# A change to a kernel

A Trainium2 kernel in Tile for eight cores. Each change is traced through the code before it is run; then its result is given, and at the end why.

## The inputs

From the reference program:

~~~python
D_MODEL = 1024
BATCH = 1
SEQ = 256
DEPTH = 1
CHUNK = 64
NORM_EPS = 1e-6
SSM_D_INNER = 2 * D_MODEL
SSM_HEAD_DIM = 64
SSM_HEADS = SSM_D_INNER // SSM_HEAD_DIM
SSM_GROUPS = 4
SSM_STATE = 128
SSM_CONV = 4
SSM_XBC = SSM_D_INNER + 2 * SSM_GROUPS * SSM_STATE
ATT_HEADS = 16
ATT_HEAD_DIM = 64
ATT_WIDTH = ATT_HEADS * ATT_HEAD_DIM
KV_LATENT = 256
IDX_HEADS = 8
IDX_HEAD_DIM = 64
TOPK_MAX = 256
Q_BLOCK = 128
MOE_GROUPS = 4
MOE_EXPERTS = 8
MOE_TOPK = 2
MOE_FF = 256
N_BRANCHES = 2
IN_SIZES = (SSM_D_INNER, SSM_XBC, SSM_HEADS, ATT_WIDTH, KV_LATENT,
            IDX_HEADS * IDX_HEAD_DIM, IDX_HEAD_DIM, IDX_HEADS, N_BRANCHES * D_MODEL)
IN_TOTAL = 9064
kernel_name = "hybrid_ssd_dsa_hmoe_block"
~~~

The reference program's inputs, by name, type and shape, before any split over the cores:

~~~text
x: bfloat16 [1, 256, 1024]
norm_mix_g: bfloat16 [1, 1024]
w_in: bfloat16 [1, 1024, 9064]
conv_w: bfloat16 [1, 4, 3072]
conv_b: bfloat16 [1, 3072]
dt_bias: bfloat16 [1, 32]
a_log: bfloat16 [1, 32]
d_skip: bfloat16 [1, 32]
ssm_norm_g: bfloat16 [1, 2048]
kv_norm_g: bfloat16 [1, 256]
w_uk: bfloat16 [1, 16, 256, 64]
w_uv: bfloat16 [1, 16, 256, 64]
gate_b: bfloat16 [1, 2, 1024]
w_branch_ssm: bfloat16 [1, 2048, 1024]
w_branch_att: bfloat16 [1, 1024, 1024]
w_out: bfloat16 [1, 1024, 1024]
norm_ffn_g: bfloat16 [1, 1024]
w_group: bfloat16 [1, 1024, 4]
b_group: bfloat16 [1, 4]
w_router: bfloat16 [1, 4, 1024, 8]
b_router: bfloat16 [1, 4, 8]
w_e1: bfloat16 [1, 4, 8, 1024, 256]
w_e3: bfloat16 [1, 4, 8, 1024, 256]
w_e2: bfloat16 [1, 4, 8, 256, 1024]
norm_final_g: bfloat16 [1024]
~~~

## The kernel

This version passes the check below. Parts that the changes do not touch are left out, as marked.

~~~python
import numpy as np
import concourse.bass as bass
from concourse import mybir
BF = mybir.dt.bfloat16
F32 = mybir.dt.float32
F16 = mybir.dt.float16
A = mybir.AluOpType
ACT = mybir.ActivationFunctionType
AX = mybir.AxisListType
EPS = 1e-6
CORES = ("core_a", "core_b", "hbm")
O_Z, O_XS, O_B, O_C, O_DT, O_Q = 0, 2048, 4096, 4608, 5120, 5152
O_CKV, O_QI, O_KI, O_WI, O_G0, O_G1 = 6176, 6432, 6944, 7008, 7016, 8040
def input_shard_spec():
    return {
        "w_branch_ssm": (None, None, CORES),
        "w_branch_att": (None, None, CORES),
        "w_out": (None, None, CORES),
        "w_uk": (None, CORES, None, None),
        "w_uv": (None, CORES, None, None),
        "a_log": (None, CORES),
        "d_skip": (None, CORES),
# ... lines 23 to 31 left out
def _tables():
    f = np.float32
    ident = np.eye(128, dtype=f)
    p = np.arange(128)
    sumhead = (p[:, None] % 32 == np.arange(32)[None, :]).astype(f)
    iota = np.broadcast_to(np.arange(64, dtype=f)[None, :], (128, 64))
    t1 = np.concatenate([ident, sumhead, iota, np.ones((128, 128), f)], 1)
    t2 = np.zeros((8, 128, 19), f)
    vis = np.zeros((8, 32, 256), f)
    own = np.zeros((8, 128, 32), np.float16)
    k = np.arange(256)
    for c in range(8):
        for hh in range(2):
# ... lines 45 to 53 left out
        for i in range(16):
            own[c, 16 * c + i, i] = 1
    sel = np.zeros((4, 4, 128), f)
    for h in range(4):
        sel[h, h] = 1
    h16 = np.float16
# ... lines 60 to 62 left out
    t0 = p[:, None]
    dist = np.concatenate([np.abs(t0 - np.arange(128)[None]), np.abs(t0 + 128 - k[None])], 1).astype(h16)
    rps = (p[:, None] % 16 == np.arange(32)[None, :]).astype(h16)
    t3 = np.concatenate([np.eye(128, dtype=h16), tri, maskx, dist, rps, np.ones((128, 128), h16)], 1)
    return t1, t2, vis, own, sel, t3
def kernel(tc, ins, outs):
    nc = tc.nc
    out = outs[0]
    t1, t2, vis_t, own_t, sel_t, t3 = _tables()
    d_t1 = nc.inline_tensor(t1, "c_t1")
    d_t2 = nc.inline_tensor(t2, "c_t2")
    d_vis = nc.inline_tensor(vis_t, "c_vis")
    d_own = nc.inline_tensor(own_t, "c_own")
    d_sel = nc.inline_tensor(sel_t, "c_sel")
    d_t3 = nc.inline_tensor(t3, "c_t3")
    with tc.sbuf_pool(name="sb", bufs=1) as sb, tc.psum_pool(name="ps", bufs=8) as pp:
        def T(shape, dt, name, tag=None):
            return sb.tile(shape, dt, name=name, tag=tag or name)
        def P(name="ps", shape=(128, 512), dt=F32):
            return pp.tile(list(shape), dt, name=name, tag="ps")
        pid = nc.sync.partition_id()
        pida = nc.scalar.partition_id()
# ... lines 85 to 87 left out
        wA = T([128, 8, 128], BF, "wA", "wA2")
        wB = T([128, 8, 68], BF, "wB")
        w_in = ins["w_in"][0]
        def win(dst, off, n, stride):
            nc.sync.dma_start(
                out=dst, in_=w_in[:, bass.ds(pid * stride + off, n)].rearrange("(k p) c -> p k c", p=128))
        nc.gpsimd.memset(wA[:, :, 64:96], 0.0)
        ident = T([128, 352], F32, "tab1")
        nc.scalar.dma_start(out=ident[:], in_=d_t1[:, :])
        win(wA[:, :, 0:64], O_QI, 64, 64)
        win(wA[:, :, 64:65], O_WI, 1, 1)
        win(wA[:, :, 96:112], O_CKV, 16, 16)
        win(wA[:, :, 112:128], O_CKV + 128, 16, 16)
        nc.sync.dma_start(out=wB[:, :, 0:64], in_=w_in[:, O_KI:O_KI + 64].rearrange("(k p) c -> p k c", p=128))
        win(wB[:, :, 64:68], O_DT, 4, 4)
        gm = T([128, 8], BF, "gm")
        nc.scalar.dma_start(out=gm[:], in_=ins["norm_mix_g"][0].rearrange("(k p) -> p k", p=128))
        tab2 = T([128, 19], F32, "tab2")
        nc.scalar.dma_start(out=tab2[:], in_=d_t2[bass.ds(pida, 1), :, :].rearrange("o p f -> (o p) f"))
        cwx = T([128, 2, 4], BF, "cwx")
        cwb = T([128, 2, 4], BF, "cwb")
        cbr = T([1, 512], BF, "cbr")
        gq = nc.scalar
        gidx = pida // 2
        conv_w, conv_b = ins["conv_w"][0], ins["conv_b"]
        for kk in range(4):
            gq.dma_start(out=cwx[:, :, kk], in_=conv_w[kk, bass.ds(pida * 256, 256)].rearrange("(p j) -> p j", j=2))
            for b in range(2):
                gq.dma_start(out=cwb[:, b, kk:kk + 1],
                             in_=conv_w[kk, bass.ds(gidx * 128 + 2048 + 512 * b, 128)].rearrange("(p o) -> p o", o=1))
        gq.dma_start(out=cbr[:, 0:256], in_=conv_b[:, bass.ds(pida * 256, 256)])
        for b in range(2):
            gq.dma_start(out=cbr[:, 256 + 128 * b:384 + 128 * b], in_=conv_b[:, bass.ds(gidx * 128 + 2048 + 512 * b, 128)])
        dtb = T([128, 2], BF, "dtb")
        gq.dma_start(out=dtb[64:68, 0:1], in_=ins["dt_bias"][0].rearrange("(p o) -> p o", o=1))
        gq.dma_start(out=dtb[64:68, 1:2], in_=ins["a_log"][0].rearrange("(p o) -> p o", o=1))
        sel = T([128, 4, 128], F32, "sel")
        gq.dma_start(out=sel[64:68, :, :], in_=d_sel[:, :, :])
        wBC = T([128, 8, 256], BF, "wBC", "wBC4")
        wXS = T([128, 8, 256], BF, "wXS", "wXS4")
        wZ = T([128, 8, 256], BF, "wZ")
        wQ = T([128, 8, 128], BF, "wQ", "wQ2")
        wG = T([128, 8, 256], BF, "wG")
# ... lines 131 to 134 left out
        vis = T([32, 256], F32, "vis")
        nc.sync.dma_start(out=vis[:], in_=d_vis[bass.ds(pid, 1), :, :].rearrange("o p f -> (o p) f"))
        tab3 = T([128, 1184], F16, "tab3")
        nc.sync.dma_start(out=tab3[:], in_=d_t3[:, :])
        wuk = T([128, 2, 2, 64], BF, "wuk")
        wuv = T([128, 2, 2, 64], BF, "wuv")
        for h in range(2):
            nc.sync.dma_start(out=wuk[:, :, h, :], in_=ins["w_uk"][0, h].rearrange("(j p) d -> p j d", p=128))
            nc.sync.dma_start(out=wuv[:, :, h, :], in_=ins["w_uv"][0, h].rearrange("(j p) d -> p j d", p=128))
        win(wQ[:], O_Q, 128, 128)
        win(wZ[:], O_Z, 256, 256)
        gkv = T([128, 2], BF, "gkv")
        gq.dma_start(out=gkv[:], in_=ins["kv_norm_g"][0].rearrange("(j p) -> p j", p=128))
        dsk = T([128, 1], BF, "dsk")
        for h in range(4):
            gq.dma_start(out=dsk[32 * h:32 * h + 32, 0:1], in_=ins["d_skip"][0:1, h:h + 1].broadcast_to([32, 1]))
        ngs = T([128, 2], BF, "ngs")
        gq.dma_start(out=ngs[:], in_=ins["ssm_norm_g"][0].rearrange("(p j) -> p j", j=2))
        gb = T([128, 2], BF, "gb")
        gq.dma_start(out=gb[:], in_=ins["gate_b"][0].rearrange("j p -> p j"))
        win(wG[:, :, 0:128], O_G0, 128, 128)
        win(wG[:, :, 128:256], O_G1, 128, 128)
        xo = T([128, 2, 128], BF, "xo")
        nc.sync.dma_start(out=xo[:], in_=ins["x"][0][:, bass.ds(pid * 128, 128)].rearrange("(j p) c -> p j c", p=128))
        wbs = T([128, 8, 256], BF, "wbs")
        nc.sync.dma_start(out=wbs[:], in_=ins["w_branch_ssm"][0].rearrange("(r p j) c -> p r (j c)", r=8, j=2))
        wba = T([128, 8, 128], BF, "wba")
        nc.sync.dma_start(out=wba[:], in_=ins["w_branch_att"][0].rearrange("(r p) c -> p r c", p=128))
        wo = T([128, 8, 128], BF, "wo")
        nc.sync.dma_start(out=wo[:], in_=ins["w_out"][0].rearrange("(r p) c -> p r c", p=128))
        wr = T([128, 36], BF, "wr")
        gq.dma_start(out=wr[:, 0:4], in_=ins["w_group"][0])
        gq.dma_start(out=wr[:, 4:36].rearrange("p (g e) -> p g e", g=4), in_=ins["w_router"][0].rearrange("g p e -> p g e"))
        gfo = T([128, 1], BF, "gfo")
        gq.dma_start(out=gfo[:], in_=ins["norm_ffn_g"][0, bass.ds(pida * 128, 128)].rearrange("(p o) -> p o", o=1))
        gff = T([128, 8], BF, "gff")
        gq.dma_start(out=gff[:], in_=ins["norm_ffn_g"][0].rearrange("(k p) -> p k", p=128))
        rb = T([128, 36], BF, "rb")
        gq.dma_start(out=rb[:, 0:4], in_=ins["b_group"][0:1, :].broadcast_to([128, 4]))
        gq.dma_start(out=rb[:, 4:36], in_=ins["b_router"][0:1].rearrange("o g e -> o (g e)").broadcast_to([128, 32]))
        own = T([128, 32], F16, "own")
        nc.sync.dma_start(out=own[:], in_=d_own[bass.ds(pid, 1), :, :].rearrange("o p f -> (o p) f"))
        gfin = T([64, 1024], BF, "gfin")
        nc.sync.dma_start(out=gfin[:], in_=ins["norm_final_g"].rearrange("(o f) -> o f", o=1).broadcast_to([64, 1024]))
        we = T([128, 4, 8, 512], BF, "we")
        w2 = T([128, 4, 2, 1024], BF, "w2")
        for e in range(4):
            nc.sync.dma_start(out=we[:, e, :, 0:256], in_=ins["w_e1"][0, 0, e].rearrange("(k p) f -> p k f", p=128))
            nc.sync.dma_start(out=we[:, e, :, 256:512], in_=ins["w_e3"][0, 0, e].rearrange("(k p) f -> p k f", p=128))
        for e in range(4):
            nc.sync.dma_start(out=w2[:, e], in_=ins["w_e2"][0, 0, e].rearrange("(k p) f -> p k f", p=128))
        identf = ident[:, 0:128]
        sumhead = ident[:, 128:160]
        iota = ident[:, 160:224]
        onesf = ident[:, 224:352]
        id16, tri, maskx = tab3[:, 0:128], tab3[:, 128:256], tab3[:, 256:640]
        dist, rps, ones16 = tab3[:, 640:1024], tab3[:, 1024:1056], tab3[:, 1056:1184]
        mh = T([128, 8], F32, "mh")
        nc.gpsimd.memset(mh[:], -0.5)
        e_c = T([128, 1], F32, "e_c")
# ... lines 195 to 199 left out
        yr = T([128, 8, 2, 256], F16, "yr")
        ar = T([128, 8, 256], F16, "ar")
        mr = T([128, 8, 256], F16, "mr")
        x1r = T([128, 8, 2, 128], F16, "x1r")
        lgr = T([128, 8, 80], F32, "lgr")
        por = T([128, 2, 1024], BF, "por")
        oall = T([128, 2, 1024], BF, "oall")
        with tc.collective(
# ... lines 208 to 210 left out
        ) as cc:
            S = list(cc.sems)
            def bc(sem, pairs, acquire, repeat=None, rearrange=None):
                inc = 0
                for dst, src in pairs:
                    kw = {"repeat": repeat} if repeat else {"rearrange": rearrange}
                    inc += cc.remote_dma_broadcast_einops(dst, src, remote_sem=sem, **kw)
                cc.wait_inc(sem, inc, acquire=[acquire])
# ... lines 219 to 228 left out
            nc.vector.tensor_scalar(hn[:, 0, :], xt[:, 0, :], rsx[:, 0:1], None, A.mult)
            nc.scalar.activation(hn[:, 1, :], xt[:, 1, :], ACT.Copy, scale=rsx[:, 1:2])
            gmf = T([128, 8], F32, "gmf")
            nc.gpsimd.tensor_copy(gmf[:], gm[:])
# ... lines 233 to 240 left out
            def proj(wtile, M, both, name):
                ps = P(name, (128, 256))
                n = 16 if both else 8
                i = 0
                for part in ([hi, lo] if both else [hi]):
                    for k in range(8):
                        nc.tensor.matmul(ps[0:M, :], lhsT=wtile(k), rhs=part[:, k, :], start=(i == 0), stop=(i == n - 1))
                        i += 1
                return ps
            psA = proj(lambda k: wA[:, k, :], 128, True, "psA")
            mA = T([128, 256], F32, "mA")
            nc.vector.tensor_copy(mA[0:65, :], psA[0:65, :])
# ... lines 253 to 256 left out
            psB = proj(lambda k: wB[:, k, :], 68, True, "psB")
# ... lines 258 to 304 left out
            cwf = T([128, 4, 4], F32, "cwf")
            nc.gpsimd.tensor_copy(cwf[:, 0:2, :], cwx[:])
            nc.gpsimd.tensor_copy(cwf[:, 2:4, :], cwb[:])
            dg = T([128, 4, 4, 128], BF, "dg")
            for c in range(4):
                for kk in range(4):
                    nc.gpsimd.tensor_scalar(dg[:, c, kk, :], identf, cwf[:, c, kk:kk + 1], None, A.mult)
            u = T([128, 4, 259], F16, "u")
            nc.gpsimd.memset(u[:, :, 0:3], 0.0)
            onesb = T([1, 256], BF, "onesb")
            nc.gpsimd.memset(onesb[:], 1.0)
            lhs = [lambda k: wXS[:, k, 0::2], lambda k: wXS[:, k, 1::2],
                   lambda k: wBC[:, k, 0:128], lambda k: wBC[:, k, 128:256]]
            bias = [cbr[:, 0:256:2], cbr[:, 1:256:2], cbr[:, 256:384], cbr[:, 384:512]]
            cv = T([128, 4, 256], F16, "cv")
            th = T([128, 6, 256], F16, "th")
            for c in (2, 3, 0, 1):
# ... lines 322 to 324 left out
                nc.tensor.matmul(pc[:], lhsT=bias[c], rhs=onesb[:], start=True, stop=False)
# ... lines 326 to 348 left out
            for s in range(2):
                for j in range(2):
                    nc.vector.tensor_tensor(
                        xd[:, s, j, :].rearrange("p (h q) -> p h q", h=4),
                        pxt[:, (s * 2 + j) * 128:(s * 2 + j + 1) * 128].rearrange("p (h q) -> p h q", h=4),
                        dct[:, 0, s, :].unsqueeze(2).broadcast_to([128, 4, 32]), A.mult)
            zy = T([128, 2, 2, 256], F32, "zy", "lo4")
            zs, yz = zy[:, 0], zy[:, 1]
            for j in range(2):
                ps = proj(lambda k: wZ[:, k, j::2], 128, False, "pz")
                nc.scalar.activation(th[:, 4 + j, :], ps[:], ACT.Tanh, scale=0.5)
                nc.vector.scalar_tensor_tensor(zs[:, j, :], th[:, 4 + j, :], 1.0, ps[:], A.add, A.mult)
            dskf = T([128, 3], F32, "dskf")
            nc.gpsimd.tensor_copy(dskf[:, 0:1], dsk[:])
            nc.gpsimd.tensor_copy(dskf[:, 1:3], ngs[:])
            yds = T([128, 2, 2, 256], F32, "yds", "xt4")
            yd, ysq = yds[:, 0], yds[:, 1]
            for j in range(2):
                py = P("py", (128, 256))
                for h in range(4):
                    nc.tensor.matmul(py[32 * h:32 * h + 32, :], lhsT=xd[:, 0, j, 32 * h:32 * h + 32], rhs=wd[:, h, 0:256],
                                     start=True, stop=False, tile_position=(0, 32 * h), skip_group_check=True)
                for h in range(4):
                    nc.tensor.matmul(py[32 * h:32 * h + 32, 128:256], lhsT=xd[:, 1, j, 32 * h:32 * h + 32],
                                     rhs=wd[:, h, 256:384], start=False, stop=True, tile_position=(0, 32 * h),
                                     skip_group_check=True)
                nc.vector.scalar_tensor_tensor(yd[:, j, :], cv[:, j, :], dskf[:, 0:1], py[:], A.mult, A.add)
# ... lines 376 to 392 left out
            nc.gpsimd.tensor_tensor(rsy[:], ssg[:], mh[:, 0:2], A.pow)
            def colbcast(rs, name):
                dgr = T([128, 2, 128], F32, name, "dgr")
                for t in range(2):
                    nc.vector.tensor_scalar(dgr[:, t, :], identf, rs[:, t:t + 1], None, A.mult)
                pb = P("pb", (128, 256))
                nc.tensor.matmul(pb[:], lhsT=onesf, rhs=dgr[:].rearrange("p t f -> p (t f)"), start=True, stop=True)
                return pb
            pb = colbcast(rsy, "dgy")
            y16 = T([128, 2, 256], F16, "y16")
            for j in range(2):
                nc.vector.scalar_tensor_tensor(y16[:, j, :], yz[:, j, :], dskf[:, 1 + j:2 + j], pb[:], A.mult, A.mult)
# ... lines 405 to 419 left out
            gkf = T([128, 2], F32, "gkf")
            nc.gpsimd.tensor_copy(gkf[:], gkv[:])
# ... lines 422 to 481 left out
            nc.gpsimd.tensor_scalar(gbf[:], gb[:], 0.5, None, A.mult)
# ... lines 483 to 494 left out
            gfof = T([128, 1], F32, "gfof")
            nc.gpsimd.tensor_copy(gfof[:], gfo[:])
            nc.gpsimd.tensor_scalar(wrf[:], wr[:], gfof[:, 0:1], None, A.mult)
            pbs = P("pbs", (128, 256))
            for r in range(8):
                for j in range(2):
                    nc.tensor.matmul(pbs[:], lhsT=wbs[:, r, j * 128:(j + 1) * 128], rhs=yr[:, r, j, :],
# ... lines 502 to 534 left out
            L = T([128, 2, 40], F32, "L")
# ... lines 536 to 616 left out
            gfff = T([128, 8], F32, "gfff")
            nc.gpsimd.tensor_copy(gfff[:], gff[:])
            idb = T([128, 128], BF, "idb")
            nc.gpsimd.tensor_copy(idb[:], identf)
            part = T([128, 2, 1024], BF, "part", "wXS4")
            def experts(rd):
# ... lines 623 to 649 left out
                GT = T([128, 2, 256], F16, "GT")
                hT = T([128, 2, 2, 128], BF, "hT")
                ob = T([128, 2, 1024], BF, "ob", "wBC4")
                for q in range(2):
                    ph = P("ph", (128, 512))
                    for k in range(8):
                        for e in range(2):
                            nc.tensor.matmul(ph[64 * e:64 * e + 64, :], lhsT=xs[:, k, (2 * q + e) * 64:(2 * q + e) * 64 + 64],
                                             rhs=we[:, 2 * q + e, k, :], start=(k == 0), stop=(k == 7),
                                             tile_position=(0, 64 * e), skip_group_check=True)
                    pgt = P("pgt", (128, 256), F16)
                    for j in range(2):
                        nc.tensor.transpose(pgt[:, j * 128:(j + 1) * 128],
                                            Sg[:, 4 * j + 2 * q:4 * j + 2 * q + 2, :].rearrange("p e s -> p (e s)"), id16)
                    nc.scalar.copy(GT[:, q, :], pgt[:])
                    tht = T([128, 256], F32, "tht%d" % q)
                    nc.scalar.activation(tht[:], ph[:, 0:256], ACT.Tanh, scale=0.5)
                    hs = T([128, 256], F32, "hs%d" % q)
                    nc.vector.scalar_tensor_tensor(hs[:], tht[:], 1.0, ph[:, 0:256], A.add, A.mult)
                    hid = T([128, 256], BF, "hid%d" % q)
                    nc.vector.tensor_tensor(hid[:], hs[:], ph[:, 256:512], A.mult)
# ... lines 671 to 685 left out
                for hf in range(2):
# ... lines 687 to 704 left out
            rpsb = T([128, 32], BF, "rpsb")
            nc.gpsimd.tensor_copy(rpsb[:], rps)
            pf = [P("pf", (64, 512)) for _ in range(2)]
            for hf in range(2):
                for j in range(2):
                    nc.tensor.matmul(pf[hf][32 * j:32 * j + 32, :], lhsT=own[:], rhs=x1r[:, 4 * hf:4 * hf + 4, j, :],
                                     start=True, stop=False, tile_position=(0, 32 * j), skip_group_check=True)
                for j in range(2):
                    nc.tensor.matmul(pf[hf][32 * j:32 * j + 32, :], lhsT=rpsb[:], rhs=por[:, j, hf * 512:(hf + 1) * 512],
                                     start=False, stop=True, tile_position=(0, 32 * j), skip_group_check=True)
            sf = T([64, 2], F32, "sf")
            for hf in range(2):
                nc.scalar.activation(junk[0:64, hf * 512:(hf + 1) * 512], pf[hf][:], ACT.Square, accum_out=sf[:, hf:hf + 1])
            sft = T([64, 1], F32, "sft")
            nc.vector.tensor_tensor(sft[:], sf[:, 0:1], sf[:, 1:2], A.add)
            nc.vector.tensor_scalar(sft[:], sft[:], 1.0 / 1024, EPS, A.mult, A.add)
            rsf = T([64, 1], F32, "rsf")
            nc.gpsimd.tensor_tensor(rsf[:], sft[:], mh[0:64, 0:1], A.pow)
            of = T([64, 1024], BF, "of")
            for hf in range(2):
                nc.vector.scalar_tensor_tensor(of[:, hf * 512:(hf + 1) * 512], pf[hf][:], rsf[:, 0:1],
                                               gfin[:, hf * 512:(hf + 1) * 512], A.mult, A.mult)
            bc(S[10], [(oall[:, 0, :], of[0:16, :]), (oall[:, 1, :], of[32:48, :])], oall[:], repeat="R p f -> S (R p) f")
            for j in range(2):
                nc.sync.dma_start(out=out[0, j * 128:(j + 1) * 128, :], in_=oall[:, j, :])
~~~

## The check

Each version is built for the chip and then run in the instruction-level simulator with its race detector on. The run must end, and the outputs must be finite and agree with the reference within bounds. A version can fail by a data race, a semaphore race, a deadlock, NaN or inf, wrong values, a read of memory that it has not written, or a refusal by the build. The simulator fills memory that was never written with NaN and refuses most reads of bytes that still belong to an earlier tile. Tile gives a tile its slot at its first write; tiles of one tag take their slots in the order in which the code first writes them, while other ready work may be reordered; a deadlock over slots is found when the kernel is built.

## Change 1, to the kernel above

~~~diff
--- before.py
+++ after.py
@@ -35,10 +35,10 @@
     p = np.arange(128)
     sumhead = (p[:, None] % 32 == np.arange(32)[None, :]).astype(f)
     iota = np.broadcast_to(np.arange(64, dtype=f)[None, :], (128, 64))
-    t1 = np.concatenate([ident, sumhead, iota, np.ones((128, 128), f)], 1)
+    t1 = np.concatenate([ident, sumhead, iota, np.ones((128, 128), f), (p[:, None] % 32 == p[None, :] % 32).astype(f)], 1)
     t2 = np.zeros((8, 128, 19), f)
     vis = np.zeros((8, 32, 256), f)
-    own = np.zeros((8, 128, 32), np.float16)
+    own = np.zeros((8, 128, 64), np.float16)
     k = np.arange(256)
     for c in range(8):
         for hh in range(2):
@@ -52,7 +52,7 @@
                 t = j * 128 + 16 * c + i
                 vis[c, j * 16 + i] = np.where(k < (t // 64 + 1) * 64, 0.0, -1e30)
         for i in range(16):
-            own[c, 16 * c + i, i] = 1
+            own[c, 16 * c + i, i] = own[c, 16 * c + i, 48 + i] = 1
     sel = np.zeros((4, 4, 128), f)
     for h in range(4):
         sel[h, h] = 1
@@ -62,7 +62,9 @@
     maskx = np.concatenate([mask, np.zeros((128, 128), h16), mask], 1)
     t0 = p[:, None]
     dist = np.concatenate([np.abs(t0 - np.arange(128)[None]), np.abs(t0 + 128 - k[None])], 1).astype(h16)
-    rps = (p[:, None] % 16 == np.arange(32)[None, :]).astype(h16)
+    r16 = (p[:, None] % 16 == np.arange(16)[None, :]).astype(h16)
+    z16 = np.zeros_like(r16)
+    rps = np.concatenate([r16, z16, z16, r16], 1)
     t3 = np.concatenate([np.eye(128, dtype=h16), tri, maskx, dist, rps, np.ones((128, 128), h16)], 1)
     return t1, t2, vis, own, sel, t3
 def kernel(tc, ins, outs):
@@ -92,7 +94,7 @@
             nc.sync.dma_start(
                 out=dst, in_=w_in[:, bass.ds(pid * stride + off, n)].rearrange("(k p) c -> p k c", p=128))
         nc.gpsimd.memset(wA[:, :, 64:96], 0.0)
-        ident = T([128, 352], F32, "tab1")
+        ident = T([128, 480], F32, "tab1")
         nc.scalar.dma_start(out=ident[:], in_=d_t1[:, :])
         win(wA[:, :, 0:64], O_QI, 64, 64)
         win(wA[:, :, 64:65], O_WI, 1, 1)
@@ -100,31 +102,28 @@
         win(wA[:, :, 112:128], O_CKV + 128, 16, 16)
         nc.sync.dma_start(out=wB[:, :, 0:64], in_=w_in[:, O_KI:O_KI + 64].rearrange("(k p) c -> p k c", p=128))
         win(wB[:, :, 64:68], O_DT, 4, 4)
-        gm = T([128, 8], BF, "gm")
-        nc.scalar.dma_start(out=gm[:], in_=ins["norm_mix_g"][0].rearrange("(k p) -> p k", p=128))
-        tab2 = T([128, 19], F32, "tab2")
-        nc.scalar.dma_start(out=tab2[:], in_=d_t2[bass.ds(pida, 1), :, :].rearrange("o p f -> (o p) f"))
-        cwx = T([128, 2, 4], BF, "cwx")
-        cwb = T([128, 2, 4], BF, "cwb")
-        cbr = T([1, 512], BF, "cbr")
-        gq = nc.scalar
-        gidx = pida // 2
-        conv_w, conv_b = ins["conv_w"][0], ins["conv_b"]
-        for kk in range(4):
-            gq.dma_start(out=cwx[:, :, kk], in_=conv_w[kk, bass.ds(pida * 256, 256)].rearrange("(p j) -> p j", j=2))
-            for b in range(2):
-                gq.dma_start(out=cwb[:, b, kk:kk + 1],
-                             in_=conv_w[kk, bass.ds(gidx * 128 + 2048 + 512 * b, 128)].rearrange("(p o) -> p o", o=1))
-        gq.dma_start(out=cbr[:, 0:256], in_=conv_b[:, bass.ds(pida * 256, 256)])
+        pidg = nc.gpsimd.partition_id()
+        prm = T([48, 128], BF, "prm")
+        nc.gpsimd.memset(prm[:], 0.0)
+        gq = nc.gpsimd
+        gidx = pidg // 2
+        conv_w, conv_b = ins["conv_w"][0], ins["conv_b"][0]
+        gq.dma_start(out=prm[0:8, :], in_=ins["norm_mix_g"][0].rearrange("(k p) -> k p", p=128))
         for b in range(2):
-            gq.dma_start(out=cbr[:, 256 + 128 * b:384 + 128 * b], in_=conv_b[:, bass.ds(gidx * 128 + 2048 + 512 * b, 128)])
+            gq.dma_start(out=prm[32 + 4 * b:36 + 4 * b, :], in_=conv_w[:, bass.ds(gidx * 128 + 2048 + 512 * b, 128)])
+            gq.dma_start(out=prm[42 + b:43 + b, :], in_=ins["conv_b"][:, bass.ds(gidx * 128 + 2048 + 512 * b, 128)])
+        gq.dma_start(out=prm[24:32, :].rearrange("(k j) p -> k j p", j=2), in_=conv_w[:, bass.ds(pidg * 256, 256)].rearrange("k (j p) -> k j p", j=2))
+        gq.dma_start(out=prm[40:42, :], in_=conv_b[bass.ds(pidg * 256, 256)].rearrange("(j p) -> j p", j=2))
+        gq.dma_start(out=prm[8:16, :], in_=ins["norm_ffn_g"][0].rearrange("(k p) -> k p", p=128))
+        gq.dma_start(out=prm[16:18, :], in_=ins["kv_norm_g"][0].rearrange("(k p) -> k p", p=128))
+        gq.dma_start(out=prm[18:20, :], in_=ins["gate_b"][0])
+        gq.dma_start(out=prm[20:22, :], in_=ins["ssm_norm_g"][0].rearrange("(j p) -> j p", j=2))
+        gq.dma_start(out=prm[22:23, :], in_=ins["norm_ffn_g"][:, bass.ds(pidg * 128, 128)])
         dtb = T([128, 2], BF, "dtb")
         gq.dma_start(out=dtb[64:68, 0:1], in_=ins["dt_bias"][0].rearrange("(p o) -> p o", o=1))
         gq.dma_start(out=dtb[64:68, 1:2], in_=ins["a_log"][0].rearrange("(p o) -> p o", o=1))
-        sel = T([128, 4, 128], F32, "sel")
-        gq.dma_start(out=sel[64:68, :, :], in_=d_sel[:, :, :])
+        wXS = T([128, 8, 256], BF, "wXS", "wXS4")
         wBC = T([128, 8, 256], BF, "wBC", "wBC4")
-        wXS = T([128, 8, 256], BF, "wXS", "wXS4")
         wZ = T([128, 8, 256], BF, "wZ")
         wQ = T([128, 8, 128], BF, "wQ", "wQ2")
         wG = T([128, 8, 256], BF, "wG")
@@ -134,61 +133,67 @@
         win(wXS[:], O_XS, 256, 256)
         vis = T([32, 256], F32, "vis")
         nc.sync.dma_start(out=vis[:], in_=d_vis[bass.ds(pid, 1), :, :].rearrange("o p f -> (o p) f"))
-        tab3 = T([128, 1184], F16, "tab3")
+        sel = T([128, 4, 128], F32, "sel")
+        nc.sync.dma_start(out=sel[64:68, :, :], in_=d_sel[:, :, :])
+        tab2 = T([128, 19], F32, "tab2")
+        nc.sync.dma_start(out=tab2[:], in_=d_t2[bass.ds(pid, 1), :, :].rearrange("o p f -> (o p) f"))
+        tab3 = T([128, 1216], F16, "tab3")
         nc.sync.dma_start(out=tab3[:], in_=d_t3[:, :])
+        late = []
+        def ld(o, i):
+            late.append(nc.sync.dma_start(out=o, in_=i))
+        def lwin(dst, off, n):
+            ld(dst, w_in[:, bass.ds(pid * n + off, n)].rearrange("(k p) c -> p k c", p=128))
+        lwin(wZ[:], O_Z, 256)
         wuk = T([128, 2, 2, 64], BF, "wuk")
         wuv = T([128, 2, 2, 64], BF, "wuv")
+        lwin(wQ[:], O_Q, 128)
         for h in range(2):
-            nc.sync.dma_start(out=wuk[:, :, h, :], in_=ins["w_uk"][0, h].rearrange("(j p) d -> p j d", p=128))
-            nc.sync.dma_start(out=wuv[:, :, h, :], in_=ins["w_uv"][0, h].rearrange("(j p) d -> p j d", p=128))
-        win(wQ[:], O_Q, 128, 128)
-        win(wZ[:], O_Z, 256, 256)
-        gkv = T([128, 2], BF, "gkv")
-        gq.dma_start(out=gkv[:], in_=ins["kv_norm_g"][0].rearrange("(j p) -> p j", p=128))
-        dsk = T([128, 1], BF, "dsk")
-        for h in range(4):
-            gq.dma_start(out=dsk[32 * h:32 * h + 32, 0:1], in_=ins["d_skip"][0:1, h:h + 1].broadcast_to([32, 1]))
-        ngs = T([128, 2], BF, "ngs")
-        gq.dma_start(out=ngs[:], in_=ins["ssm_norm_g"][0].rearrange("(p j) -> p j", j=2))
-        gb = T([128, 2], BF, "gb")
-        gq.dma_start(out=gb[:], in_=ins["gate_b"][0].rearrange("j p -> p j"))
-        win(wG[:, :, 0:128], O_G0, 128, 128)
-        win(wG[:, :, 128:256], O_G1, 128, 128)
+            ld(wuk[:, :, h, :], ins["w_uk"][0, h].rearrange("(j p) d -> p j d", p=128))
+            ld(wuv[:, :, h, :], ins["w_uv"][0, h].rearrange("(j p) d -> p j d", p=128))
+        dsk = T([128, 2], BF, "dsk")
+        for h in range(2):
+            gq.dma_start(out=dsk[64 * h:64 * h + 64, :], in_=ins["d_skip"][0:1, h::2].broadcast_to([64, 2]))
+        lwin(wG[:, :, 0:128], O_G0, 128)
+        lwin(wG[:, :, 128:256], O_G1, 128)
+        wbs = T([128, 8, 2, 128], BF, "wbs")
+        ld(wbs[:], ins["w_branch_ssm"][0].rearrange("(r j p) c -> p r j c", r=8, j=2))
         xo = T([128, 2, 128], BF, "xo")
-        nc.sync.dma_start(out=xo[:], in_=ins["x"][0][:, bass.ds(pid * 128, 128)].rearrange("(j p) c -> p j c", p=128))
-        wbs = T([128, 8, 256], BF, "wbs")
-        nc.sync.dma_start(out=wbs[:], in_=ins["w_branch_ssm"][0].rearrange("(r p j) c -> p r (j c)", r=8, j=2))
+        ld(xo[:], ins["x"][0][:, bass.ds(pid * 128, 128)].rearrange("(j p) c -> p j c", p=128))
         wba = T([128, 8, 128], BF, "wba")
-        nc.sync.dma_start(out=wba[:], in_=ins["w_branch_att"][0].rearrange("(r p) c -> p r c", p=128))
+        ld(wba[:], ins["w_branch_att"][0].rearrange("(r p) c -> p r c", p=128))
         wo = T([128, 8, 128], BF, "wo")
-        nc.sync.dma_start(out=wo[:], in_=ins["w_out"][0].rearrange("(r p) c -> p r c", p=128))
+        ld(wo[:], ins["w_out"][0].rearrange("(r p) c -> p r c", p=128))
         wr = T([128, 36], BF, "wr")
         gq.dma_start(out=wr[:, 0:4], in_=ins["w_group"][0])
         gq.dma_start(out=wr[:, 4:36].rearrange("p (g e) -> p g e", g=4), in_=ins["w_router"][0].rearrange("g p e -> p g e"))
-        gfo = T([128, 1], BF, "gfo")
-        gq.dma_start(out=gfo[:], in_=ins["norm_ffn_g"][0, bass.ds(pida * 128, 128)].rearrange("(p o) -> p o", o=1))
-        gff = T([128, 8], BF, "gff")
-        gq.dma_start(out=gff[:], in_=ins["norm_ffn_g"][0].rearrange("(k p) -> p k", p=128))
         rb = T([128, 36], BF, "rb")
         gq.dma_start(out=rb[:, 0:4], in_=ins["b_group"][0:1, :].broadcast_to([128, 4]))
         gq.dma_start(out=rb[:, 4:36], in_=ins["b_router"][0:1].rearrange("o g e -> o (g e)").broadcast_to([128, 32]))
-        own = T([128, 32], F16, "own")
-        nc.sync.dma_start(out=own[:], in_=d_own[bass.ds(pid, 1), :, :].rearrange("o p f -> (o p) f"))
-        gfin = T([64, 1024], BF, "gfin")
-        nc.sync.dma_start(out=gfin[:], in_=ins["norm_final_g"].rearrange("(o f) -> o f", o=1).broadcast_to([64, 1024]))
+        own = T([128, 64], F16, "own")
+        gq.dma_start(out=own[:], in_=d_own[bass.ds(pidg, 1), :, :].rearrange("o p f -> (o p) f"))
+        gfin = T([128, 256], BF, "gfin")
+        for q in range(4):
+            gq.dma_start(out=gfin[32 * q:32 * q + 32, :],
+                         in_=ins["norm_final_g"][256 * q:256 * q + 256].rearrange("(o f) -> o f", o=1).broadcast_to([32, 256]))
         we = T([128, 4, 8, 512], BF, "we")
         w2 = T([128, 4, 2, 1024], BF, "w2")
+        nlate = len(late)
         for e in range(4):
-            nc.sync.dma_start(out=we[:, e, :, 0:256], in_=ins["w_e1"][0, 0, e].rearrange("(k p) f -> p k f", p=128))
-            nc.sync.dma_start(out=we[:, e, :, 256:512], in_=ins["w_e3"][0, 0, e].rearrange("(k p) f -> p k f", p=128))
+            ld(we[:, e, :, 0:256], ins["w_e1"][0, 0, e].rearrange("(k p) f -> p k f", p=128))
+            ld(we[:, e, :, 256:512], ins["w_e3"][0, 0, e].rearrange("(k p) f -> p k f", p=128))
         for e in range(4):
-            nc.sync.dma_start(out=w2[:, e], in_=ins["w_e2"][0, 0, e].rearrange("(k p) f -> p k f", p=128))
+            ld(w2[:, e], ins["w_e2"][0, 0, e].rearrange("(k p) f -> p k f", p=128))
+        SYNC = mybir.DependencyInfo(mybir.DependencyClass.Sync, mybir.DependencyReason.DATA)
+        for i in range(2, len(late)):
+            tc.add_manual_dep(late[i].ins, late[i - (2 if i < nlate else 1)].ins.name, SYNC, reason="bounded queue")
         identf = ident[:, 0:128]
         sumhead = ident[:, 128:160]
         iota = ident[:, 160:224]
         onesf = ident[:, 224:352]
+        qsum = ident[:, 352:480]
         id16, tri, maskx = tab3[:, 0:128], tab3[:, 128:256], tab3[:, 256:640]
-        dist, rps, ones16 = tab3[:, 640:1024], tab3[:, 1024:1056], tab3[:, 1056:1184]
+        dist, rps, ones16 = tab3[:, 640:1024], tab3[:, 1024:1088], tab3[:, 1088:1216]
         mh = T([128, 8], F32, "mh")
         nc.gpsimd.memset(mh[:], -0.5)
         e_c = T([128, 1], F32, "e_c")
@@ -203,7 +208,7 @@
         x1r = T([128, 8, 2, 128], F16, "x1r")
         lgr = T([128, 8, 80], F32, "lgr")
         por = T([128, 2, 1024], BF, "por")
-        oall = T([128, 2, 1024], BF, "oall")
+        oall = T([128, 8, 256], BF, "oall")
         with tc.collective(
             replica_groups=[list(range(8))],
             shared_outs=[b[:] for b in (qx, call, am, ssr, yr, ar, mr, x1r, lgr, por, oall)],
@@ -228,8 +233,15 @@
             hn = T([128, 2, 1024], F32, "hn", "hn8")
             nc.vector.tensor_scalar(hn[:, 0, :], xt[:, 0, :], rsx[:, 0:1], None, A.mult)
             nc.scalar.activation(hn[:, 1, :], xt[:, 1, :], ACT.Copy, scale=rsx[:, 1:2])
-            gmf = T([128, 8], F32, "gmf")
-            nc.gpsimd.tensor_copy(gmf[:], gm[:])
+            idb = T([128, 128], BF, "idb")
+            nc.vector.tensor_copy(idb[:], identf)
+            pprm = P("pprm", (128, 48), BF)
+            nc.tensor.transpose(pprm[:], prm[:], idb[0:48, 0:48])
+            pcol = T([128, 48], F32, "pcol")
+            nc.vector.tensor_copy(pcol[:], pprm[:])
+            gmf = pcol[:, 0:8]
+            cbm = T([128, 4], F32, "cbm")
+            nc.vector.tensor_copy(cbm[:], pcol[:, 40:44])
             hi = T([128, 8, 256], F16, "hi")
             lo = T([128, 8, 256], F16, "lo", "lo4")
             for k in range(8):
@@ -238,6 +250,14 @@
                     nc.tensor.transpose(pt[:, j * 128:(j + 1) * 128], hn[:, j, k * 128:(k + 1) * 128], identf)
                 nc.scalar.activation(hi[:, k, :], pt[:], ACT.Copy, scale=gmf[:, k:k + 1])
                 nc.vector.scalar_tensor_tensor(lo[:, k, :], pt[:], gmf[:, k:k + 1], hi[:, k, :], A.mult, A.subtract)
+            dg = T([128, 4, 5, 128], BF, "dg")
+            for (c0, eng) in ((2, nc.vector), (0, nc.gpsimd)):
+                o = 24 if c0 == 0 else 32
+                for jj in range(2):
+                    eng.tensor_tensor(dg[:, c0 + jj, 0:4, :], idb[:].unsqueeze(1).broadcast_to([128, 4, 128]),
+                                      (pcol[:, o + jj:o + 8:2] if c0 == 0 else pcol[:, o + 4 * jj:o + 4 * jj + 4]).unsqueeze(2).broadcast_to([128, 4, 128]), A.mult)
+            nc.gpsimd.tensor_tensor(dg[:, :, 4, :], idb[:].unsqueeze(1).broadcast_to([128, 4, 128]),
+                                    cbm[:].unsqueeze(2).broadcast_to([128, 4, 128]), A.mult)
             def proj(wtile, M, both, name):
                 ps = P(name, (128, 256))
                 n = 16 if both else 8
@@ -247,14 +267,21 @@
                         nc.tensor.matmul(ps[0:M, :], lhsT=wtile(k), rhs=part[:, k, :], start=(i == 0), stop=(i == n - 1))
                         i += 1
                 return ps
-            psA = proj(lambda k: wA[:, k, :], 128, True, "psA")
+            psA = P("psA", (128, 256))
+            psB = P("psB", (128, 256))
+            for k in range(8):
+                for i, part in enumerate((hi, lo)):
+                    st, sp = (k == 0 and i == 0), (k == 7 and i == 1)
+                    nc.tensor.matmul(psA[:], lhsT=wA[:, k, :], rhs=part[:, k, :], start=st, stop=sp)
+                    nc.tensor.matmul(psB[0:68, :], lhsT=wB[:, k, :], rhs=part[:, k, :], start=st, stop=sp)
             mA = T([128, 256], F32, "mA")
-            nc.vector.tensor_copy(mA[0:65, :], psA[0:65, :])
+            evA = nc.vector.tensor_copy(mA[0:65, :], psA[0:65, :])
+            for i in range(2):
+                tc.add_manual_dep(late[i].ins, evA.ins.name, SYNC, reason="index exchange first")
             c16 = T([128, 256], F16, "c16")
             nc.scalar.copy(c16[96:128, :], psA[96:128, :])
             bc(S[0], [(qx[:], mA[0:65, :].rearrange("p (j t) -> p j t", j=2))], qx[:], rearrange="R p j (S i) -> S p R j i")
             bc(S[1], [(call[:, 0, :], c16[96:112, :]), (call[:, 1, :], c16[112:128, :])], call[:], repeat="R p f -> S (R p) f")
-            psB = proj(lambda k: wB[:, k, :], 68, True, "psB")
             kT = T([128, 256], F32, "kT")
             nc.scalar.copy(kT[0:64, :], psB[0:64, :])
             dtbf = T([128, 2], F32, "dtbf")
@@ -302,27 +329,19 @@
             mk = T([32, 256], BF, "mk")
             nc.vector.tensor_scalar(mk[:], sc[:], -1e38, 1e30, A.is_gt, A.mult)
             bc(S[2], [(am[:, 0, :], mk[0:16, :]), (am[:, 1, :], mk[16:32, :])], am[:], repeat="R p f -> S (R p) f")
-            cwf = T([128, 4, 4], F32, "cwf")
-            nc.gpsimd.tensor_copy(cwf[:, 0:2, :], cwx[:])
-            nc.gpsimd.tensor_copy(cwf[:, 2:4, :], cwb[:])
-            dg = T([128, 4, 4, 128], BF, "dg")
-            for c in range(4):
-                for kk in range(4):
-                    nc.gpsimd.tensor_scalar(dg[:, c, kk, :], identf, cwf[:, c, kk:kk + 1], None, A.mult)
             u = T([128, 4, 259], F16, "u")
             nc.gpsimd.memset(u[:, :, 0:3], 0.0)
-            onesb = T([1, 256], BF, "onesb")
+            onesb = T([128, 256], BF, "onesb")
             nc.gpsimd.memset(onesb[:], 1.0)
-            lhs = [lambda k: wXS[:, k, 0::2], lambda k: wXS[:, k, 1::2],
+            lhs = [lambda k: wXS[:, k, 0:128], lambda k: wXS[:, k, 128:256],
                    lambda k: wBC[:, k, 0:128], lambda k: wBC[:, k, 128:256]]
-            bias = [cbr[:, 0:256:2], cbr[:, 1:256:2], cbr[:, 256:384], cbr[:, 384:512]]
             cv = T([128, 4, 256], F16, "cv")
             th = T([128, 6, 256], F16, "th")
             for c in (2, 3, 0, 1):
                 ps = proj(lhs[c], 128, False, "pxb")
                 nc.scalar.copy(u[:, c, 3:259], ps[:])
                 pc = P("pc", (128, 256))
-                nc.tensor.matmul(pc[:], lhsT=bias[c], rhs=onesb[:], start=True, stop=False)
+                nc.tensor.matmul(pc[:], lhsT=dg[:, c, 4, :], rhs=onesb[:], start=True, stop=False)
                 for kk in range(4):
                     nc.tensor.matmul(pc[:], lhsT=dg[:, c, kk, :], rhs=u[:, c, kk:kk + 256], start=False, stop=(kk == 3))
                 nc.scalar.activation(th[:, c, :], pc[:], ACT.Tanh, scale=0.5)
@@ -347,32 +366,30 @@
                     nc.tensor.transpose(pxt[:, (s * 2 + j) * 128:(s * 2 + j + 1) * 128], cv[:, j, s * 128:(s + 1) * 128], id16)
             xd = T([128, 2, 2, 128], F16, "xd")
             for s in range(2):
-                for j in range(2):
-                    nc.vector.tensor_tensor(
-                        xd[:, s, j, :].rearrange("p (h q) -> p h q", h=4),
-                        pxt[:, (s * 2 + j) * 128:(s * 2 + j + 1) * 128].rearrange("p (h q) -> p h q", h=4),
-                        dct[:, 0, s, :].unsqueeze(2).broadcast_to([128, 4, 32]), A.mult)
+                nc.vector.tensor_tensor(
+                    xd[:, s].rearrange("p j (h q) -> p (j h) q", h=2),
+                    pxt[:, s * 256:(s + 1) * 256].rearrange("p (h q) -> p h q", h=4),
+                    dct[:, 0, s, :].unsqueeze(2).broadcast_to([128, 4, 64]), A.mult)
             zy = T([128, 2, 2, 256], F32, "zy", "lo4")
             zs, yz = zy[:, 0], zy[:, 1]
             for j in range(2):
-                ps = proj(lambda k: wZ[:, k, j::2], 128, False, "pz")
+                ps = proj(lambda k: wZ[:, k, j * 128:(j + 1) * 128], 128, False, "pz")
                 nc.scalar.activation(th[:, 4 + j, :], ps[:], ACT.Tanh, scale=0.5)
                 nc.vector.scalar_tensor_tensor(zs[:, j, :], th[:, 4 + j, :], 1.0, ps[:], A.add, A.mult)
-            dskf = T([128, 3], F32, "dskf")
-            nc.gpsimd.tensor_copy(dskf[:, 0:1], dsk[:])
-            nc.gpsimd.tensor_copy(dskf[:, 1:3], ngs[:])
+            dskf = T([128, 2], F32, "dskf")
+            nc.gpsimd.tensor_copy(dskf[:], dsk[:])
             yds = T([128, 2, 2, 256], F32, "yds", "xt4")
             yd, ysq = yds[:, 0], yds[:, 1]
             for j in range(2):
                 py = P("py", (128, 256))
-                for h in range(4):
-                    nc.tensor.matmul(py[32 * h:32 * h + 32, :], lhsT=xd[:, 0, j, 32 * h:32 * h + 32], rhs=wd[:, h, 0:256],
-                                     start=True, stop=False, tile_position=(0, 32 * h), skip_group_check=True)
-                for h in range(4):
-                    nc.tensor.matmul(py[32 * h:32 * h + 32, 128:256], lhsT=xd[:, 1, j, 32 * h:32 * h + 32],
-                                     rhs=wd[:, h, 256:384], start=False, stop=True, tile_position=(0, 32 * h),
+                for h in range(2):
+                    nc.tensor.matmul(py[64 * h:64 * h + 64, :], lhsT=xd[:, 0, j, 64 * h:64 * h + 64], rhs=wd[:, 2 * j + h, 0:256],
+                                     start=True, stop=False, tile_position=(0, 64 * h), skip_group_check=True)
+                for h in range(2):
+                    nc.tensor.matmul(py[64 * h:64 * h + 64, 128:256], lhsT=xd[:, 1, j, 64 * h:64 * h + 64],
+                                     rhs=wd[:, 2 * j + h, 256:384], start=False, stop=True, tile_position=(0, 64 * h),
                                      skip_group_check=True)
-                nc.vector.scalar_tensor_tensor(yd[:, j, :], cv[:, j, :], dskf[:, 0:1], py[:], A.mult, A.add)
+                nc.vector.scalar_tensor_tensor(yd[:, j, :], cv[:, j, :], dskf[:, j:j + 1], py[:], A.mult, A.add)
                 nc.vector.tensor_tensor(yz[:, j, :], yd[:, j, :], zs[:, j, :], A.mult)
                 nc.scalar.activation(ysq[:, j, :], yz[:, j, :], ACT.Square)
             pss = P("pss", (128, 2))
@@ -401,7 +418,7 @@
             pb = colbcast(rsy, "dgy")
             y16 = T([128, 2, 256], F16, "y16")
             for j in range(2):
-                nc.vector.scalar_tensor_tensor(y16[:, j, :], yz[:, j, :], dskf[:, 1 + j:2 + j], pb[:], A.mult, A.mult)
+                nc.vector.scalar_tensor_tensor(y16[:, j, :], yz[:, j, :], pcol[:, 20 + j:21 + j], pb[:], A.mult, A.mult)
             bc(S[4], [(yr[:], y16[:])], yr[:], repeat="R p j f -> S p R j f")
             ps = proj(lambda k: wQ[:, k, :], 128, False, "pq")
             qT = T([128, 256], F16, "qT")
@@ -417,8 +434,7 @@
             rsc = T([128, 2], F32, "rsc")
             nc.vector.tensor_scalar(msc[:], pcs[:], 1.0 / 256, EPS, A.mult, A.add)
             nc.gpsimd.tensor_tensor(rsc[:], msc[:], mh[:, 0:2], A.pow)
-            gkf = T([128, 2], F32, "gkf")
-            nc.gpsimd.tensor_copy(gkf[:], gkv[:])
+            gkf = pcol[:, 16:18]
             pb = colbcast(rsc, "dgc")
             cn = T([128, 2, 256], F16, "cn")
             for j in range(2):
@@ -479,7 +495,7 @@
             nc.scalar.copy(a16[:], pav[:])
             bc(S[5], [(ar[:], a16[:])], ar[:], repeat="R p f -> S p R f")
             gbf = T([128, 2], F32, "gbf")
-            nc.gpsimd.tensor_scalar(gbf[:], gb[:], 0.5, None, A.mult)
+            nc.gpsimd.tensor_scalar(gbf[:], pcol[:, 18:20], 0.5, None, A.mult)
             tg = T([128, 2, 256], F32, "tg", "csq2")
             for j in range(2):
                 ps = proj(lambda k: wG[:, k, j * 128:(j + 1) * 128], 128, False, "pg")
@@ -492,13 +508,11 @@
             xoT = T([128, 256], F32, "xoT")
             nc.scalar.copy(xoT[:], pxo[:])
             wrf = T([128, 36], F32, "wrf")
-            gfof = T([128, 1], F32, "gfof")
-            nc.gpsimd.tensor_copy(gfof[:], gfo[:])
-            nc.gpsimd.tensor_scalar(wrf[:], wr[:], gfof[:, 0:1], None, A.mult)
+            nc.gpsimd.tensor_scalar(wrf[:], wr[:], pcol[:, 22:23], None, A.mult)
             pbs = P("pbs", (128, 256))
             for r in range(8):
                 for j in range(2):
-                    nc.tensor.matmul(pbs[:], lhsT=wbs[:, r, j * 128:(j + 1) * 128], rhs=yr[:, r, j, :],
+                    nc.tensor.matmul(pbs[:], lhsT=wbs[:, r, j, :], rhs=yr[:, r, j, :],
                                      start=(r == 0 and j == 0), stop=(r == 7 and j == 1))
             m0 = T([128, 256], F32, "m0")
             nc.vector.scalar_tensor_tensor(m0[:], tg[:, 0, :], 1.0, pbs[:], A.add, A.mult)
@@ -614,10 +628,7 @@
             nc.vector.tensor_reduce(cmx[:], pcnt[:], AX.X, A.max)
             cmi = T([128, 1], mybir.dt.int32, "cmi")
             nc.vector.tensor_copy(cmi[:], cmx[:])
-            gfff = T([128, 8], F32, "gfff")
-            nc.gpsimd.tensor_copy(gfff[:], gff[:])
-            idb = T([128, 128], BF, "idb")
-            nc.gpsimd.tensor_copy(idb[:], identf)
+            gfff = pcol[:, 8:16]
             part = T([128, 2, 1024], BF, "part", "wXS4")
             def experts(rd):
                 if rd:
@@ -650,24 +661,20 @@
                 GT = T([128, 2, 256], F16, "GT")
                 hT = T([128, 2, 2, 128], BF, "hT")
                 ob = T([128, 2, 1024], BF, "ob", "wBC4")
+                ph = [P("ph", (128, 512)) for _ in range(2)]
                 for q in range(2):
-                    ph = P("ph", (128, 512))
                     for k in range(8):
                         for e in range(2):
-                            nc.tensor.matmul(ph[64 * e:64 * e + 64, :], lhsT=xs[:, k, (2 * q + e) * 64:(2 * q + e) * 64 + 64],
+                            nc.tensor.matmul(ph[q][64 * e:64 * e + 64, :], lhsT=xs[:, k, (2 * q + e) * 64:(2 * q + e) * 64 + 64],
                                              rhs=we[:, 2 * q + e, k, :], start=(k == 0), stop=(k == 7),
                                              tile_position=(0, 64 * e), skip_group_check=True)
-                    pgt = P("pgt", (128, 256), F16)
-                    for j in range(2):
-                        nc.tensor.transpose(pgt[:, j * 128:(j + 1) * 128],
-                                            Sg[:, 4 * j + 2 * q:4 * j + 2 * q + 2, :].rearrange("p e s -> p (e s)"), id16)
-                    nc.scalar.copy(GT[:, q, :], pgt[:])
+                for q in range(2):
                     tht = T([128, 256], F32, "tht%d" % q)
-                    nc.scalar.activation(tht[:], ph[:, 0:256], ACT.Tanh, scale=0.5)
+                    nc.scalar.activation(tht[:], ph[q][:, 0:256], ACT.Tanh, scale=0.5)
                     hs = T([128, 256], F32, "hs%d" % q)
-                    nc.vector.scalar_tensor_tensor(hs[:], tht[:], 1.0, ph[:, 0:256], A.add, A.mult)
+                    nc.vector.scalar_tensor_tensor(hs[:], tht[:], 1.0, ph[q][:, 0:256], A.add, A.mult)
                     hid = T([128, 256], BF, "hid%d" % q)
-                    nc.vector.tensor_tensor(hid[:], hs[:], ph[:, 256:512], A.mult)
+                    nc.vector.tensor_tensor(hid[:], hs[:], ph[q][:, 256:512], A.mult)
                     pht = P("pht", (128, 256), BF)
                     for j in range(2):
                         nc.tensor.transpose(pht[:, j * 128:(j + 1) * 128], hid[:, j * 128:(j + 1) * 128], idb[:])
@@ -683,6 +690,12 @@
                             nc.vector.tensor_copy(ob[:, q, 0:512], pe2[:])
                         else:
                             nc.scalar.copy(ob[:, q, 512:1024], pe2[:])
+                for q in range(2):
+                    pgt = P("pgt", (128, 256), F16)
+                    for j in range(2):
+                        nc.tensor.transpose(pgt[:, j * 128:(j + 1) * 128],
+                                            Sg[:, 4 * j + 2 * q:4 * j + 2 * q + 2, :].rearrange("p e s -> p (e s)"), id16)
+                    nc.scalar.copy(GT[:, q, :], pgt[:])
                 for hf in range(2):
                     for j in range(2):
                         pm = P("pm", (128, 512))
@@ -702,28 +715,31 @@
                 for rd in range(1, 4):
                     experts(rd)
             bc(S[9], [(por[:], part[:])], por[:], rearrange="R (S i) j f -> S (R i) j f")
-            rpsb = T([128, 32], BF, "rpsb")
+            rpsb = T([128, 64], BF, "rpsb")
             nc.gpsimd.tensor_copy(rpsb[:], rps)
-            pf = [P("pf", (64, 512)) for _ in range(2)]
-            for hf in range(2):
-                for j in range(2):
-                    nc.tensor.matmul(pf[hf][32 * j:32 * j + 32, :], lhsT=own[:], rhs=x1r[:, 4 * hf:4 * hf + 4, j, :],
-                                     start=True, stop=False, tile_position=(0, 32 * j), skip_group_check=True)
-                for j in range(2):
-                    nc.tensor.matmul(pf[hf][32 * j:32 * j + 32, :], lhsT=rpsb[:], rhs=por[:, j, hf * 512:(hf + 1) * 512],
-                                     start=False, stop=True, tile_position=(0, 32 * j), skip_group_check=True)
-            sf = T([64, 2], F32, "sf")
-            for hf in range(2):
-                nc.scalar.activation(junk[0:64, hf * 512:(hf + 1) * 512], pf[hf][:], ACT.Square, accum_out=sf[:, hf:hf + 1])
-            sft = T([64, 1], F32, "sft")
-            nc.vector.tensor_tensor(sft[:], sf[:, 0:1], sf[:, 1:2], A.add)
-            nc.vector.tensor_scalar(sft[:], sft[:], 1.0 / 1024, EPS, A.mult, A.add)
-            rsf = T([64, 1], F32, "rsf")
-            nc.gpsimd.tensor_tensor(rsf[:], sft[:], mh[0:64, 0:1], A.pow)
-            of = T([64, 1024], BF, "of")
-            for hf in range(2):
-                nc.vector.scalar_tensor_tensor(of[:, hf * 512:(hf + 1) * 512], pf[hf][:], rsf[:, 0:1],
-                                               gfin[:, hf * 512:(hf + 1) * 512], A.mult, A.mult)
-            bc(S[10], [(oall[:, 0, :], of[0:16, :]), (oall[:, 1, :], of[32:48, :])], oall[:], repeat="R p f -> S (R p) f")
-            for j in range(2):
-                nc.sync.dma_start(out=out[0, j * 128:(j + 1) * 128, :], in_=oall[:, j, :])
+            pf = P("pf", (128, 256))
+            for j in range(2):
+                for q in range(4):
+                    nc.tensor.matmul(pf[32 * q:32 * q + 32, :], lhsT=own[:, 32 * j:32 * j + 32], rhs=x1r[:, 2 * q:2 * q + 2, j, :],
+                                     start=(j == 0), stop=False, tile_position=(0, 32 * q), skip_group_check=True)
+            for j in range(2):
+                for q in range(4):
+                    nc.tensor.matmul(pf[32 * q:32 * q + 32, :], lhsT=rpsb[:, 32 * j:32 * j + 32],
+                                     rhs=por[:, j, q * 256:(q + 1) * 256], start=False, stop=(j == 1),
+                                     tile_position=(0, 32 * q), skip_group_check=True)
+            sf = T([128, 1], F32, "sf")
+            nc.scalar.activation(junk[:, 0:256], pf[:], ACT.Square, accum_out=sf[:])
+            pq = P("psf", (128, 1))
+            nc.tensor.matmul(pq[:], lhsT=qsum, rhs=sf[:], start=True, stop=True)
+            sft = T([128, 1], F32, "sft")
+            nc.vector.tensor_scalar(sft[:], pq[:], 1.0 / 1024, EPS, A.mult, A.add)
+            rsf = T([128, 1], F32, "rsf")
+            nc.gpsimd.tensor_tensor(rsf[:], sft[:], mh[:, 0:1], A.pow)
+            of = T([128, 256], BF, "of")
+            nc.vector.scalar_tensor_tensor(of[:], pf[:], rsf[:, 0:1], gfin[:], A.mult, A.mult)
+            bc(S[10], [(oall[:], of[:])], oall[:], repeat="R p f -> S p R f")
+            for q in range(4):
+                for j in range(2):
+                    eng = nc.sync if j == 0 else nc.scalar
+                    eng.dma_start(out=out[0, j * 128:(j + 1) * 128, q * 256:(q + 1) * 256].rearrange("(r i) f -> i r f", r=8),
+                                  in_=oall[32 * q + 16 * j:32 * q + 16 * j + 16, :, :])
~~~

### Trace

1. Hunks in order.
- `t1` gains a 128-column `p%32` equality block; `own` becomes 64 wide; `rps` becomes 64 wide.
- `ident` becomes [128, 480] and `tab3` 1216 wide.
- `gm`, `cwx`, `cwb`, `cbr`, `gkv`, `ngs`, `gb`, `gfo`, `gff` give way to rows of `prm` [48,128], loaded on the GpSimd queue.
- `sel` and `tab2` move to sync. Weight loads are collected in `late` with manual dependencies.
- `dsk`, `wbs`, `gfin`, `oall` change layout.
- `prm` is transposed into `pprm` and copied to `pcol`. `dg` is built early with a fifth (bias) slot.
- `psA`/`psB` are interleaved. Channels go from `2p+j` to `128j+p`.
- `experts` splits its `q` loop. The final norm uses 128 partitions and one PSUM tile for `pf`.

2. Tables. `tab3`: 128+128+384+384+64+128 = 1216, and the slices 640:1024, 1024:1088, 1088:1216 agree. `ident`: 352+128 = 480, so `qsum` = 352:480 agrees.

3. Is every byte of `prm` defined before the transpose? `nc.gpsimd.memset(prm[:], 0.0)` covers all 48 rows. DMAs then fill 0-7, 8-15, 16-17, 18-19, 20-21, 22, 24-31, 32-39, 40-41, 42-43. Rows 23 and 44-47 stay zero. The later column reads use only filled rows, so nothing is unwritten.

4. One of those DMAs needs care: `prm[24:32, :].rearrange("(k j) p -> k j p", j=2)`. The destination names partition 24+2k+j: k=0 gives 24, 25; k=1 gives 26, 27; k=3 gives 30, 31. In the source `"k (j p) -> k j p"` k cannot be folded with j, since k strides a full conv row. The Trainium skill's DMA page warns that an SBUF-side pattern whose non-leading dim steps whole partitions builds but mis-addresses on the chip. Taken literally, j=1 would land beyond partitions 24, 26, 28, 30's own row, and rows 25, 27, 29, 31 would keep zero. Against that, k steps two rows and j one row with count 2, so this destination is one uniform run of eight partitions and folds exactly into a single leading dim. The printed lines do not show whether the lowering folds it, or whether the simulator applies the chip's rule. This stays open as the main risk.

5. Transpose legality: input [48,128] BF, identity `idb[0:48, 0:48]` BF, output `pprm` (128,48) BF. The PSUM page says 2-byte transposes write pairs; unit step and 48 elements make whole words. `idb` is written by VectorE just before, and its later GpSimd copy is removed, so `experts` reads the same tile. Legal.

6. Convolution indices. For c=0: `pcol[:, 24:32:2]` has four entries, rows 24, 26, 28, 30 = taps 0..3 at j=0. For c=1: 25, 27, 29, 31. For c=2: 32:36. For c=3: 36:40. `cbm` = 40:44 is in order c=0..3. Bias: `lhsT=dg[:, c, 4, :]` is diagonal, and with `onesb` [128,256] of ones it yields bias[p] in every column. `start=True` stands on that matmul and stop on kk=3. The GpSimd operands are all in SBUF. The sums are right.

7. Head layout. Channel 128j+p has head 2j+p//64. `xd` for s=0 reads `pxt` columns 0:256 as four heads of 64, scaled by `dct[:, 0, s, :]`; its output view `(j h)` is in the same order. `py` rows 64h use `wd[:, 2*j + h, ...]`. `dsk[64h:64h+64]` loads `h::2`, heads h and h+2, so column j is head 2j+h. `wZ`, `ssm_norm_g` and `wbs` all use (j p). Consistent throughout.

8. Do `py`'s starts erase one another? Head 0 writes quadrants 0-1 and head 1 quadrants 2-3 over columns 0:256; the second pass accumulates on 128:256 without start. The PSUM page limits a clear to the written quadrants, so they are independent.

9. Can the manual dependencies form a cycle? `late[0]` (`wZ`) and `late[1]` (`wQ`) wait for `evA`; `late[2]` waits for `late[0]`; the first `we` load waits for its predecessor, and the chain ends at `w2`. `evA` needs `psA`, hence `wA`, `hi`, `lo` and `pcol`. The visible `wA`/`wB` loads use `win` or plain `nc.sync.dma_start`, outside `late`; `wXS` too. `wQ`'s slot in `wQ2` is first used by `wQ` itself, so evicting its heir never precedes `evA`. No edge returns from `evA` to a late load.

10. PSUM slots: `psA` and `psB` are two of eight and sit in different banks, so their interleaved starts do not meet. In `experts`, both `ph` tiles are taken before `pht` and `pe2` cycle; `ph[q]` is released after `hid`. `pgt` comes before `pm` and fills `GT` before its use. The middle lines of `experts` are left out; with six remaining slots, no printed line closes a cycle.

11. Final block. For j=0, `own[:, 0:32]` has ones in columns 0-15; for j=1, columns 48-63 map to 16-31. So `pf` row 32q+16j+i holds token 128j+16c+i. `rpsb` mirrors this. For q=0, `x1r[:, 0:2]` is 256 columns; for q=3, `6:8` and `por` 768:1024. Starts occur once per quadrant, at j=0, and later matmuls accumulate. Every row is covered.

12. `qsum` matmul: F32 by F32, summing rows p, p+32, p+64, p+96, which are the four column quarters of one token. `gfin` rows 32q hold gains 256q onward. `junk[:, 0:256]` has its allocation left out.

13. Broadcast `"R p f -> S p R f"` gives `oall[p, R, f]`, the form already given to `ar`. The output `(r i) f -> i r f` sends r to token 16r+i, with partitions 32q+16j+i. Shapes [16,8,256] agree on both sides.

14. Space: `gfin` and `of` each shrink by 1536 bytes and `cbr` frees 1024. `dg` adds 1024, `ident` 512, `prm` 256, `pcol` 192. The total falls.

15. Weighing: indices, PSUM flags and dependency order close. The riskiest access is the `prm[24:32]` destination, uniform in partitions and read back by `pcol[:, o + jj:o + 8:2]`. Were the chip's dim-0 rule applied unfolded, odd taps' rows would be zero and values wrong. That remains a possibility, not something the lines establish; a pass is the likelier forecast.

Verdict before the run: it passes the check (chance of passing: 60 in 100).

### Result

The version read memory that it had not written, or went out of bounds.

~~~text
concourse.bass_interp.WorkerFailure: Worker process crashed during simulation: 2 (exit code 1), 3 (exit code 1), 4 (exit code 1), 5 (exit code 1), 6 (exit code 1), 7 (exit code 1), 8 (exit code 1)
Worker 2 raised ValueError: prm_120: access pattern [[256, 4], [1, 256]] at element offset 3072, with 2-byte elements, spans bytes [0, 512) of each partition, counted from the tensor's first byte there, but the tensor's bytes there are [0, 256). On trn2 a run past the end does not wrap into the next partition: it lands on whatever is allocated after the tensor in the same one. Keep the access inside the tensor, or allocate one tensor that covers the whole range
(The other workers' errors are in this exception's `raised`, and on stderr.)
~~~

## Trying a fix

Step 4 found this fault and left it open: `prm[24:32, :]` starts at element 24*128 = 3072 of `prm_120`. The `j` step of 128 joins the row's 128 elements, so `[[256, 4], [1, 256]]` takes 512 bytes per partition where the row has 256. One DMA per tap makes dim 0 carry both rows.

~~~diff
--- before.py
+++ after.py
@@ -113,5 +113,6 @@
             gq.dma_start(out=prm[32 + 4 * b:36 + 4 * b, :], in_=conv_w[:, bass.ds(gidx * 128 + 2048 + 512 * b, 128)])
             gq.dma_start(out=prm[42 + b:43 + b, :], in_=ins["conv_b"][:, bass.ds(gidx * 128 + 2048 + 512 * b, 128)])
-        gq.dma_start(out=prm[24:32, :].rearrange("(k j) p -> k j p", j=2), in_=conv_w[:, bass.ds(pidg * 256, 256)].rearrange("k (j p) -> k j p", j=2))
+        for kk in range(4):
+            gq.dma_start(out=prm[24 + 2 * kk:26 + 2 * kk, :], in_=conv_w[kk, bass.ds(pidg * 256, 256)].rearrange("(j p) -> j p", j=2))
         gq.dma_start(out=prm[40:42, :], in_=conv_b[bass.ds(pidg * 256, 256)].rearrange("(j p) -> j p", j=2))
         gq.dma_start(out=prm[8:16, :], in_=ins["norm_ffn_g"][0].rearrange("(k p) -> k p", p=128))
~~~

Each destination is now two whole rows of `prm`, the same form as `prm[40:42, :]`, and rows 24+2k+j still match the reads `pcol[:, o + jj:o + 8:2]`. No other printed `dma_start` splits the partitions of its SBUF side. Three more DMAs join the Pool queue and no space is added. The crash came early in the run, so a later race or wrong value may have been hidden; a pass is still the likelier outcome. Chance of passing: 75 in 100.

The patched version passed the check.

The pass confirms the cause and shows that no second fault lay behind it in this check; the patched version was not run on a chip. The patch cures the fault: each destination stays inside its partitions, and rows 24 to 31 are really loaded, with the order that `pcol` reads unchanged. It gives up only the single load, for four on the Pool queue.

## Why change 1 failed

The rule that decides is that an SBUF operand's partitions come from dim 0 alone; the Trainium skill's DMA page gives it, and the simulator enforces it. Before the change `cwx[:, :, kk]` kept all partitions in dim 0, and only the DRAM source was split.

By that page's trn2 measurement, the second half of each run would overwrite whatever follows `prm`, and rows 25, 27, 29 and 31 would keep the memset zero (not run).

The trace in hindsight. Step 4 found the right line and the right rule, then asserted that the destination "folds exactly into a single leading dim" and left the matter open as a question of lowering.

Two folds were arithmetically possible: k with j (256 = 2 × 128) and j with p (128 = 128 × 1). Only the first was considered; the second is the one in the message. The rearrange also kept k alone as dim 0, so the printed steps already condemned the access.

Step 3 had counted rows 24-31 as filled before that was settled, and step 6 read `pcol[:, 24:32:2]` and its odd partner as eight good rows on that basis. In the patched version both counts are true. Step 15 turned the open question into a pass. It also misnamed the harm: by step 6's own list, rows 25, 27, 29 and 31 are all four taps at j=1, not the odd taps. The recounted sums of steps 2 and 14 hold.

To carry over. When a DMA's SBUF side is rearranged so that a partition index is split over two dims, write out each dim's step and count, and take partitions from dim 0 alone. A later dim with a count above 1 that steps a whole row runs past the tensor within its partition; by the same page, only a destination walked through a DGE shape register is exempt.
